# A change to a kernel

A Trainium2 kernel in raw Bass. Each change is traced through the code before it is run; then its result is given, and at the end why.

## The inputs

From the reference program:

~~~python
D_MODEL = 1024
BATCH = 1
SEQ = 512
DEPTH = 1
DIFF_HEADS = 4
DIFF_QK_DIM = 64
DIFF_V_DIM = 2 * DIFF_QK_DIM
DIFF_WIDTH = DIFF_HEADS * DIFF_V_DIM
MOBA_HEADS = 8
MOBA_HEAD_DIM = 64
MOBA_WIDTH = MOBA_HEADS * MOBA_HEAD_DIM
MOBA_BLOCK = 256
MOBA_TOPK = 3
MOBA_Q_CHUNK = 16
MIX_WIDTH = DIFF_WIDTH + MOBA_WIDTH
IN_WIDTH = 4 * DIFF_WIDTH + 4 * MOBA_WIDTH
N_BUCKETS = 32
MAX_DISTANCE = 128
N_BIAS_HEADS = DIFF_HEADS + MOBA_HEADS
Q_BLOCK = 128
NORM_EPS = 1e-6
SUBLN_EPS = 1e-5
NEG = -1e30
kernel_name = "hymba_diff_moba_hybrid"
_drawn_inputs = setup_inputs
def setup_inputs(seed: int = 0) -> dict:
    key = jax.random.key(seed)
    ks = jax.random.split(key, 8)
    x = jax.random.normal(ks[0], (BATCH, SEQ, D_MODEL), jnp.float32)
    norm_pre_g = 1.0 + 0.02 * jax.random.normal(ks[1], (DEPTH, D_MODEL), jnp.float32)
    w_in = jax.random.normal(ks[2], (DEPTH, D_MODEL, IN_WIDTH), jnp.float32) * D_MODEL ** -0.5
    diff_lambda = 0.1 * jax.random.normal(ks[3], (DEPTH, 4, DIFF_QK_DIM), jnp.float32)
    diff_subln_g = 1.0 + 0.02 * jax.random.normal(ks[4], (DEPTH, DIFF_V_DIM), jnp.float32)
    w_out = jax.random.normal(ks[5], (DEPTH, MIX_WIDTH, D_MODEL), jnp.float32) * MIX_WIDTH ** -0.5
    norm_post_g = 1.0 + 0.02 * jax.random.normal(ks[6], (DEPTH, D_MODEL), jnp.float32)
    rel_bias = 0.2 * jax.random.normal(ks[7], (N_BUCKETS, N_BIAS_HEADS), jnp.float32)
    return {"x": x, "norm_pre_g": norm_pre_g, "w_in": w_in, "diff_lambda": diff_lambda,
            "diff_subln_g": diff_subln_g, "w_out": w_out, "norm_post_g": norm_post_g,
            "rel_bias": rel_bias}
def setup_inputs(seed=0):
    import zlib
    import numpy as np
    out = dict(_drawn_inputs(seed))
    spreads = {}
    factors = {'diff_lambda': 8.0, 'diff_subln_g': 4.119, 'norm_post_g': 3.88}
    for name, (base, spread) in spreads.items():
        noise = np.random.default_rng([zlib.crc32(name.encode()), seed]).standard_normal(out[name].shape)
        drawn = base * np.exp(spread * noise) if base else spread * noise
        out[name] = __import__('jax').numpy.asarray(drawn.astype(out[name].dtype))
    for name, factor in factors.items():
        out[name] = (out[name] * factor).astype(out[name].dtype)
    return out
~~~

## The kernel

This version passes the check below. Parts that the changes do not touch are left out, as marked.

~~~python
import math
from contextlib import ExitStack
import concourse.bass as bass
from concourse import mybir
def bass_hymba_diff_moba_layer(
    nc: bass.Bass,
    x: bass.AP,
    norm_pre_g: bass.AP,
    w_in: bass.AP,
    diff_lambda: bass.AP,
    diff_subln_g: bass.AP,
    w_out: bass.AP,
    norm_post_g: bass.AP,
    rel_bias: bass.AP,
    out: bass.AP,
):
    fp32 = mybir.dt.float32
    fp16 = mybir.dt.float16
    ALU = mybir.AluOpType
    ACT = mybir.ActivationFunctionType
    P = 128
    SEQ, DM = x.shape[1], x.shape[2]
    TILES = SEQ // P
    KT = DM // P
    WIDTH = SEQ
    DH = 64
    CHUNKS = WIDTH // P
    DIFF_HEADS = 4
    HEADS = rel_bias.shape[1]
    BUCKETS = rel_bias.shape[0]
    MAX_DISTANCE = 128
    NORM_EPS, SUBLN_EPS = 1e-6, 1e-5
    LAMBDA_INIT = 0.8 - 0.6 * math.exp(-0.3 * 0)
    MASKED = -3e38
    W_SCALE = 64.0
    Q_SCALE = DH ** -0.5 / W_SCALE
    U_SCALE = 1.0 / W_SCALE
    ROOT_MEAN = DM ** -0.5
    GATE_SCALE = 2.0 * W_SCALE
    D = WIDTH
    GROUPS = [("v", 0, 2 * D), ("q", 0, 0), ("k", 0, D), ("q", 1, 4 * D), ("k", 1, 5 * D), ("v", 1, 6 * D),
              ("g", 1, 7 * D), ("g", 0, 3 * D)]
    GROUP = {(kind, region): g for g, (kind, region, _) in enumerate(GROUPS)}
    IN_UNITS = len(GROUPS) * TILES
    Y_UNITS = 2 * TILES
    UNITS = IN_UNITS + Y_UNITS
    QUARTERS = 4 * (len(GROUPS) + 2)
    FIRST = [("v", 0, t) for t in range(TILES)] + [("q", 0, 0), ("q", 0, 1), ("k", 0, 0)]
    ORDER = FIRST + [("k", 0, 1), ("q", 0, 2), ("q", 0, 3), ("k", 0, 2), ("k", 0, 3)]
# ... lines 50 to 52 left out
    UNIT = {name: u for u, name in enumerate(ORDER)}
    FIRST_UNITS = len(FIRST)
    def unit_of(u):
        kind, region, i = ORDER[u]
        return kind, region, i, len(GROUPS) + region if kind == "y" else GROUP[kind, region]
    LAST_OF_GROUP = [max(u for u in range(UNITS) if unit_of(u)[3] == g) for g in range(len(GROUPS) + 2)]
    STEPS = [(0, t, c) for c in range(CHUNKS) for t in (3, 0, 2, 1)]
    STEPS += [(1, t, c) for t in range(TILES) for c in range(CHUNKS)]
    NSTEP = len(STEPS)
    SLOTS = NSTEP + 2
    HALF = NSTEP // 2
    MORE = [0, 1, 2, 4, 6, 8, 10, 12, 14, 20] + list(range(24, 32))
    shares = [(2, 2) if j in MORE else (2, 1) for j in range(SLOTS)]
    quarters = iter((u, q) for u in range(FIRST_UNITS, UNITS) for q in range(4))
    FILL = [tuple([next(quarters) for _ in range(n)] for n in share) for share in shares]
    FILL_END = [[u for part in FILL[j] for u, q in part if q == 3] for j in range(SLOTS)]
    WARM_UP = 8
    STORE_SLOT = {32: 0, 33: 1}
    STRIPS_SLOT = {3: 0, 4: 1, 10: 2, 13: 3}
    GPOST_SLOT = 6
    LAST_UNIT = UNITS - 1
    FILL_LAST = [uq for uq in quarters if uq[0] < LAST_UNIT]
    FILL_LAST.sort(key=lambda uq: (uq[0] == LAST_UNIT - 1) * (1 + uq[1] // 2))
    LAST_PARTS = [slice(0, WIDTH), slice(WIDTH, 3 * WIDTH // 2), slice(3 * WIDTH // 2, DM)]
    HALF_COLS = [slice(0, WIDTH // 2), slice(WIDTH // 2, WIDTH)]
    LAST_UNITS = [u for u, q in FILL_LAST if q == 3]
    SPLIT_AT_UNIT = [[], [4, 5], [6], [7], [8, 9], [10, 11], [12, 13]]
    SPLIT_SLOTS = [0, 1] + list(range(4, 12)) + list(range(13, 29))
    SPLIT_IN_SLOT = [[14 + n for n, slot in enumerate(SPLIT_SLOTS) if slot == j] for j in range(SLOTS)]
    TURN_ORDER = [(t, half) for t in range(TILES) for half in range(2)]
    TURN_SLOT = {26: [(0, 0), (0, 1)], 27: [(1, 0), (1, 1)], 30: [(2, 0), (2, 1)], 33: [(3, 0)]}
    HALVES_SLOT = {i: i + 1 if i < NSTEP - 1 else i for i in range(NSTEP)}
    POST_SLOT = {(r, n): r * HALF + 4 * n + 5 for r in range(2) for n in range(4)}
    HT_COUNT = {1: 1, 0: 2}
    BANK = 512
    BATCHES = [[0, 1], [2, 3], [4, 5, 6], [7, 8, 9], [10, 11], [12, 13, 14], [15, 16, 17, 18, 19, 20],
               [21, 22, 23], [24, 25], [26, 27], [28, 29], [30, 31]]
    BATCH_AT = {batch[0]: batch for batch in BATCHES}
    BATCH_OF = {i: batch for batch in BATCHES for i in batch}
    def score_places():
        where = {}
        for batch in BATCHES:
            free = [BANK] * 4
            for i in sorted(batch, key=lambda i: -STEPS[i][1]):
                n = (STEPS[i][1] + 1) * P
                for m in range(2):
                    bank = next(b for b in (2 * m, 2 * m + 1) if free[b] >= n)
                    where[i, m] = (bank, BANK - free[bank])
                    free[bank] -= n
        return where
    SCORE_AT = score_places()
    def place(i):
        r, t, c = STEPS[i]
        return c * TILES + t if r == 0 else i
    def p_blocks(i):
        r, t, _ = STEPS[i]
        return (1 + r) * (t + 1)
# ... lines 110 to 113 left out
    ROW = SEQ + P
    bias_rows = nc.dram_tensor("bias_rows", (HEADS, ROW), fp32, kind="Internal")
    def strip_view(lo, hi):
        return bass.AP(tensor=bias_rows, offset=lo * ROW, ap=[[1, P], [ROW, hi - lo], [1, SEQ]])
    def first_distance(b):
        exact = BUCKETS // 2
        if b <= exact:
            return b
        return next(n for n in range(exact, SEQ + 1)
                    if n == SEQ or min(exact + int(math.log(n / exact) / math.log(MAX_DISTANCE / exact)
                                                   * (BUCKETS - exact)), BUCKETS - 1) >= b)
    ctx = ExitStack()
    with ctx:
        def sb(name, shape, dt=fp32):
            return ctx.enter_context(nc.sbuf_tensor(name, shape, dt))
        def sem(name):
            return ctx.enter_context(nc.semaphore(name))
# ... lines 131 to 136 left out
        y_sb = area[:, 2 * DM:4 * DM].rearrange("p (b d) -> p b d", b=2)
        stage = sb("stage", [P, 4, 2 * WIDTH])
# ... lines 139 to 181 left out
        y_rstd = sb("y_rstd", [P, TILES])
# ... lines 183 to 185 left out
        unit_ps = ctx.enter_context(nc.psum_tensor("unit_ps", [P, 2, 512], fp32))
        score_ps = ctx.enter_context(nc.psum_tensor("score_ps", [P, 4, 512], fp32))
        o_ps = ctx.enter_context(nc.psum_tensor("o_ps", [P, 2, 512], fp32))
        warm = gates[:, 1, 2, 0:P]
        x_first = gates[:, 1, 0:2, :].rearrange("p t (k s) -> p (t k) s", s=P)
        def x_columns(t):
            return score_ps[:, 2 * t:2 * t + 2, :].rearrange("p b (k s) -> p (b k) s", s=P)
        def x_half_rows(t):
            return x_halves[:, t - 2, :, :]
        x_loaded = [sem(f"x_loaded{t}") for t in range(TILES)]
# ... lines 196 to 204 left out
        w_loaded = [sem(f"w_loaded{i}") for i in range(4)]
        xres_loaded = [sem(f"xres_loaded{t}") for t in range(TILES)]
        stored = [sem(f"stored{i}") for i in range(2)]
        stored_last = sem("stored_last")
# ... lines 209 to 250 left out
        sub_scaled = sem("sub_scaled")
        gate_silu = sem("gate_silu")
        diff_gated = sem("diff_gated")
        gated = sem("gated")
        a_hi_ready = sem("a_hi_ready")
        a_split = sem("a_split")
        a_turned = [sem(f"a_turned{i}") for i in range(2)]
        y_weighted = sem("y_weighted")
        y_squared = sem("y_squared")
        y_part_ready = sem("y_part_ready")
        y_most_ready = sem("y_most_ready")
        last_half_done = [sem(f"last_half_done{i}") for i in range(2)]
        y_mean = sem("y_mean")
        y_rstd_ready = sem("y_rstd_ready")
        y_ready = sem("y_ready")
        diff_normed = sem("diff_normed")
        block = ctx.enter_context(nc.Block())
        @block.sync
        def _(sp):
            def load_quarter(n):
                if n >= 4:
                    sp.wait_ge(split_lo, n - 3)
                if 4 <= n < 7:
                    sp.wait_ge(first_read, n - 3)
                elif n == 7:
                    sp.wait_ge(unit_done, 1)
                g, k = n // 4, 2 * (n % 4)
                if g < len(GROUPS):
                    col = GROUPS[g][2]
                    src = w_in_v[:, k:k + 2, col:col + WIDTH]
                else:
                    col = (g - len(GROUPS)) * WIDTH
                    src = w_out_v[:, k:k + 2, col:col + WIDTH]
                sp.dma_start(stage[:, n % 4, :].rearrange("p (k n) -> p k n", k=2), src)\
                    .then_inc(w_loaded[n % 4], 16)
            def turn_probs(i):
                n = p_blocks(i)
                if i >= 2:
                    sp.wait_ge(values_done, i - 1)
                sp.wait_ge(p_split, i + 1)
                sp.dma_start_transpose(pt[:, i % 2, 0:2 * n, :], p_halves[:, i % 2, 0:2 * n * P])\
                    .then_inc(p_turned[i % 2], 16)
            def turn_a(t, half):
                n = TURN_ORDER.index((t, half))
                if t >= 2:
                    sp.wait_ge(unit_done, UNIT["y", 1, t - 2] + 1)
                sp.wait_ge(a_split, n + 1)
                sp.dma_start_transpose(at[t % 2][:, 8 * half:8 * half + 8, :], a_halves[half])\
                    .then_inc(a_turned[half], 16)
            def store_rows(t):
                sp.wait_ge(y_ready, t + 1)
                sp.dma_start(out_v[t], y_sb[:, t % 2, :]).then_inc(stored[t % 2], 16)
            def turn_x(t, h):
                sp.wait_ge(xn_lo_ready if h else xn_hi_ready, t - 1)
                sp.dma_start_transpose(ht[:, h, :, t * P:(t + 1) * P], x_half_rows(t)[:, h, :])\
                    .then_inc(x_turned[t - 2][h], 16)
            def load_x(t):
                sp.dma_start(x_sb[:, t, :], x_v[t]).then_inc(x_loaded[t], 16)
            load_x(0)
            load_quarter(0)
            load_quarter(1)
            load_x(1)
            load_quarter(2)
            load_quarter(3)
            load_x(2)
            load_x(3)
            with nc.allow_non_contiguous_dma(reason="32 x 12 table, transposed once"):
                sp.dma_start(rel_t, rel_bias.rearrange("b h -> h b")).then_inc(rel_loaded, 16)
            load_quarter(4)
            load_quarter(5)
            for h in range(2):
                turn_x(2, h)
            turn_x(3, 0)
            load_quarter(6)
            turn_x(3, 1)
            load_quarter(7)
            load_quarter(8)
            sp.dma_start(lam_in[:, :, :], diff_lambda[0].partition_broadcast(P)).then_inc(lam_loaded, 16)
            load_quarter(9)
            sp.wait_ge(row_built, 1)
            sp.dma_start(bias_rows.ap(), row_sb).then_inc(rows_stored, 16)
            load_quarter(10)
            load_quarter(11)
            sp.wait_ge(rows_stored, 16)
            sp.dma_start(strips[:, 0:DIFF_HEADS, :], strip_view(0, DIFF_HEADS)).then_inc(strips_loaded[0], 16)
            for n in range(12, 18):
                load_quarter(n)
            sp.dma_start(subln[:, :], diff_subln_g[0].partition_broadcast(P)).then_inc(subln_loaded, 16)
            for j in range(SLOTS):
# ... lines 340 to 342 left out
                for n in SPLIT_IN_SLOT[j - 1] if j else []:
                    if n + 4 < QUARTERS:
                        load_quarter(n + 4)
                    else:
                        t = n + 4 - QUARTERS
                        sp.wait_ge(split_lo, n + 1)
                        sp.dma_start(stage[:, t, :], x_v[t]).then_inc(xres_loaded[t], 16)
                if j in STRIPS_SLOT:
                    lo = DIFF_HEADS + 2 * STRIPS_SLOT[j]
                    sp.dma_start(strips[:, lo:lo + 2, :], strip_view(lo, lo + 2)).then_inc(strips_loaded[1], 16)
                if j == GPOST_SLOT:
                    sp.wait_ge(g_turned, 1)
                    sp.dma_start(g_row[:, :], norm_post_g[0].partition_broadcast(P)).then_inc(gpost_loaded, 16)
                for t, half in TURN_SLOT.get(j, []):
                    turn_a(t, half)
                if j in STORE_SLOT:
                    store_rows(STORE_SLOT[j])
            turn_a(TILES - 1, 1)
            store_rows(TILES - 2)
            for part, cols in enumerate(LAST_PARTS):
                sp.wait_ge(y_ready, TILES + part)
                sp.dma_start(out_v[TILES - 1][:, cols], y_sb[:, (TILES - 1) % 2, cols]).then_inc(stored_last, 16)
            sp.wait_ge(stored[0], 16 * 2)
            sp.wait_ge(stored[1], 16)
            sp.wait_ge(stored_last, 16 * len(LAST_PARTS))
        @block.gpsimd
        def _(pool):
            nc.gpsimd.memset(ident[:, :], 0.0).then_inc(ident_zero, 1)
            nc.gpsimd.memset(minus_half[:, :], -0.5).then_inc(consts_ready, 1)
            pool.wait_ge(ident_zero, 1)
            nc.gpsimd.affine_select(out=ident[:, :], in_=ident[:, :], compare_op=ALU.not_equal, fill=1.0,
                                    base=0, pattern=[[-1, P]], channel_multiplier=1).then_inc(consts_ready, 1)
            pool.wait_ge(consts_ready, 2)
            for t in range(TILES):
                pool.wait_ge(x_mean, t + 1)
                nc.gpsimd.tensor_tensor(x_rstd[:, t:t + 1], x_ms[:, t:t + 1], minus_half[:, 0:1],
                                        ALU.pow).then_inc(x_rstd_ready, 1)
                if t == 0:
                    pool.wait_ge(x_rstd_ready, 1)
                    nc.gpsimd.tensor_scalar(first_scale[:, :], x_rstd[:, 0:1], U_SCALE, 1.0, ALU.mult,
                                            ALU.mult).then_inc(first_scale_ready, 1)
            nc.gpsimd.memset(row_sb[:, 0:P - 1], MASKED).then_inc(row_masked, 1)
            pool.wait_ge(rel_loaded, 16)
            for b in range(BUCKETS):
                lo = first_distance(b)
                hi = first_distance(b + 1) if b + 1 < BUCKETS else SEQ + 1
                last = nc.gpsimd.tensor_copy(row_sb[:, P - 1 + lo:P - 1 + hi],
                                             rel_t[:, b:b + 1].to_broadcast([HEADS, hi - lo]))
                if b == BUCKETS - 1:
                    last.then_inc(row_built, 1)
            pool.wait_ge(subln_loaded, 16)
            keep = (1.0 - LAMBDA_INIT) ** 2
            for c in range(DIFF_HEADS):
                pool.wait_ge(sub_squared, TILES * (c + 1))
                nc.gpsimd.tensor_scalar(sub_ms[:, c, :], sub_sq[:, c, :], 1.0 / (2 * DH * keep),
                                        SUBLN_EPS / keep, ALU.mult, ALU.add).then_inc(sub_mean, 1)
                pool.wait_ge(sub_mean, c + 1)
                nc.gpsimd.tensor_tensor(sub_rstd[:, c, :], sub_ms[:, c, :], minus_half[:, :],
                                        ALU.pow).then_inc(sub_rstd_ready, 1)
                pool.wait_ge(sub_rstd_ready, c + 1)
                rows = gates[:, 0, :, c * P:(c + 1) * P]
                nc.gpsimd.tensor_tensor(rows, rows, sub_rstd[:, c, :].unsqueeze(2).to_broadcast([P, TILES, P]),
                                        ALU.mult).then_inc(sub_scaled, 1)
                pool.wait_ge(sub_scaled, c + 1)
                nc.gpsimd.tensor_tensor(rows, rows, subln[:, :].unsqueeze(1).to_broadcast([P, TILES, P]),
                                        ALU.mult).then_inc(diff_normed, 1)
            for t in range(TILES):
                i = t
                pool.wait_ge(y_squared, 2 * i + 1)
                nc.gpsimd.tensor_scalar(y_part[:, t:t + 1], y_sq[:, t, 0:1], NORM_EPS * W_SCALE ** 2, 1.0,
                                        ALU.add, ALU.mult).then_inc(y_part_ready, 1)
                pool.wait_ge(y_part_ready, i + 1)
                pool.wait_ge(y_squared, 2 * (i + 1))
                if t < TILES - 1:
                    nc.gpsimd.tensor_tensor(y_ms[:, t:t + 1], y_sq[:, t, 1:2], y_part[:, t:t + 1],
                                            ALU.add).then_inc(y_mean, 1)
                else:
                    nc.gpsimd.tensor_tensor(y_most[:, :], y_sq[:, t, 1:2], y_part[:, t:t + 1],
                                            ALU.add).then_inc(y_most_ready, 1)
                pool.wait_ge(y_mean, i + 1)
                nc.gpsimd.tensor_tensor(y_rstd[:, t:t + 1], y_ms[:, t:t + 1], minus_half[:, 0:1],
                                        ALU.pow).then_inc(y_rstd_ready, 1)
        @block.tensor
        def _(pe):
            def x_transposes(t, ks, done):
                for k in ks:
                    last = nc.tensor.transpose(score_ps[:, 2 * t + k // 4, (k % 4) * P:(k % 4 + 1) * P],
                                               x_sb[:, t, k * P:(k + 1) * P], ident[:, :])
                last.then_inc(done, 1)
            def warm_up(n):
                for _ in range(n):
                    nc.tensor.matmul(unit_ps[:, 1, 0:P], warm, warm, start=True, stop=True)
            def unit_quarter(u, q):
                kind, half, i, g = unit_of(u)
                bank = unit_ps[:, u % 2, :]
                if q == 0:
                    if u >= IN_UNITS + 2:
                        pe.wait_ge(y_weighted, u - 1 - IN_UNITS)
                    elif u >= 2:
                        pe.wait_ge(unit_freed, u - 1)
# ... lines 443 to 452 left out
                for k in (2 * q, 2 * q + 1):
                    wh, wl = w_hi[:, g % 3, k, :], w_lo[:, g % 3, k, :]
                    if kind in "qk":
                        cols = slice(i * P, (i + 1) * P)
                        terms = [(wh[:, cols], ht[:, 0, k, :]), (wh[:, cols], ht[:, 1, k, :]),
                                 (wl[:, cols], ht[:, 0, k, :])]
# ... lines 459 to 470 left out
            def first_quarter(q):
                pe.wait_ge(x_first_ready, q // 2 + 1)
                pe.wait_ge(w_loaded[q], 16)
                for k in (2 * q, 2 * q + 1):
                    cols = slice(k % 2 * WIDTH, (k % 2 + 1) * WIDTH)
                    last = nc.tensor.matmul(unit_ps[:, 0, :], x_first[:, k, :], stage[:, q, cols], start=(k == 0),
                                            stop=(k == KT - 1))
                last.then_inc(first_read if q < 3 else unit_done, 1)
# ... lines 479 to 502 left out
            def scores(i):
# ... lines 504 to 507 left out
                if i in BATCH_AT and i > 0:
                    pe.wait_ge(logits_ready, 2 * i)
                rows = slice(t * P, (t + 1) * P)
                for a, b, first, final in ((q_hi, k_hi, True, False), (q_hi, k_lo, False, False),
                                           (q_lo, k_hi, False, True)):
                    for m in range(2):
                        part = slice(m * DH, (m + 1) * DH)
                        bank, col = SCORE_AT[i, m]
                        last = nc.tensor.matmul(score_ps[:, bank, col:col + n], a[part, ch, rows], b[part, ch, 0:n],
                                                start=first, stop=final)
                if i == BATCH_OF[i][-1]:
                    last.then_inc(score_ready, 1)
            def values(i):
# ... lines 521 to 524 left out
                pe.wait_ge(unit_freed, UNIT["v", r, t] + 1)
                pe.wait_ge(p_turned[i % 2], 16 * (i // 2 + 1))
                width = 2 * DH // (1 + r)
                for m in range(1 + r):
                    col = (c if r else t) * P + m * width
                    lo = r * WIDTH + c * P + m * width
                    src = slice(lo, lo + width)
                    for k in range(t + 1):
                        block = m * (t + 1) + k
                        ph, pl = pt[:, i % 2, block, :], pt[:, i % 2, p_blocks(i) + block, :]
                        for n, (a, b) in enumerate(((ph, v_hi), (ph, v_lo), (pl, v_hi))):
                            last = nc.tensor.matmul(o_ps[:, o % 2, col:col + width], a, b[:, k, src],
                                                    start=(k == 0 and n == 0), stop=(k == t and n == 2))
                last.then_inc(values_done, 1)
            pe.wait_ge(warm_ready, 1)
            warm_up(WARM_UP)
            pe.wait_ge(consts_ready, 2)
            pe.wait_ge(gpre_loaded, 16)
            nc.tensor.transpose(unit_ps[:, 0, 0:KT], g_rows[:, :], ident[0:KT, 0:KT]).then_inc(g_turned, 1)
            pe.wait_ge(x_loaded[0], 16)
            for part in range(2):
                x_transposes(0, range(part * KT // 2, (part + 1) * KT // 2), x_first_turned)
            for q in range(4):
                first_quarter(q)
                if q in (0, 2):
                    t = q // 2
                    pe.wait_ge(xs_ready, t + 1)
                    x_transposes(t, range(KT), xt_ready)
            for u in range(1, TILES):
                late_lower_unit(u)
            for u in range(TILES, FIRST_UNITS):
                for q in range(4):
                    unit_quarter(u, q)
            for j in range(SLOTS):
                if j == 0:
                    for u, q in FILL[0][0]:
                        unit_quarter(u, q)
                for i in BATCH_AT.get(j, ()):
# ... lines 563 to 570 left out
            def last_unit(half, k_half):
                _, region, t, g = unit_of(LAST_UNIT)
                bank = unit_ps[:, LAST_UNIT % 2, :] if half == 0 else score_ps[:, 0, :]
                cols = HALF_COLS[half]
                if k_half == 0:
                    pe.wait_ge(split_lo, QUARTERS)
                    if half == 0:
                        pe.wait_ge(y_weighted, LAST_UNIT - 1 - IN_UNITS)
                    else:
                        pe.wait_ge(logits_ready, 2 * NSTEP)
# ... lines 581 to 587 left out
                if k_half == 1:
                    last.then_inc(last_half_done[half], 1)
            for u, q in FILL_LAST:
                unit_quarter(u, q)
# ... lines 592 to 596 left out
        @block.scalar
        def _(act):
            last_square = []
            def square(dst, src, done, count, scale=ROOT_MEAN):
                if last_square:
                    act.wait_ge(*last_square.pop())
                n = src.shape[-1]
                nc.scalar.activation(junk[:, 0:n], src, ACT.Square, scale=scale, accum_out=dst).then_inc(done, 1)
                last_square.append((done, count))
            def split(n):
                g, k = n // 4, 2 * (n % 4)
                act.wait_ge(w_loaded[n % 4], 16 * (n // 4 + 1))
                if g >= 3:
                    act.wait_ge(unit_done, LAST_OF_GROUP[g - 3] + 1)
                src = stage[:, n % 4, :].rearrange("p (k n) -> p k n", k=2)
                if g < len(GROUPS):
                    if n == 0:
                        act.wait_ge(g_scaled, 1)
                    nc.scalar.activation(w_hi[:, g % 3, k, :], src[:, 0, :], ACT.Copy, scale=g_cols[:, k:k + 1])
                    nc.scalar.activation(w_hi[:, g % 3, k + 1, :], src[:, 1, :], ACT.Copy,
                                         scale=g_cols[:, k + 1:k + 2]).then_inc(split_hi, 1)
                else:
                    nc.scalar.activation(w_hi[:, g % 3, k:k + 2, :], src, ACT.Copy,
                                         scale=W_SCALE).then_inc(split_hi, 1)
            def unit(u):
                kind, r, i, g = unit_of(u)
                act.wait_ge(unit_done, u + 1)
                if kind == "y":
                    square(y_sq[:, i, r:r + 1], unit_ps[:, u % 2, :], y_squared, u - IN_UNITS + 1)
                    return
                src = unit_ps[:, u % 2, :]
                if kind == "g":
                    act.wait_ge(unit_freed, u - 1)
                    act.wait_ge(logits_ready, NSTEP)
                    if r == 0 and i >= 2:
                        act.wait_ge(diff_gated, i - 1)
                    ins = nc.scalar.activation(tanh_sb[:, u % 2, :], src, ACT.Tanh, scale=0.5 * U_SCALE)
                elif u == 0:
                    act.wait_ge(first_scale_ready, 1)
                    ins = nc.scalar.activation(v_hi[:, 0, 0:WIDTH], src, ACT.Copy, scale=first_scale[:, :])
                elif kind == "v":
                    ins = nc.scalar.activation(v_hi[:, i, r * WIDTH:(r + 1) * WIDTH], src, ACT.Copy,
                                               scale=U_SCALE)
                elif kind == "q":
                    ins = nc.scalar.activation(q_hi[:, r * CHUNKS + i, :], src, ACT.Copy, scale=Q_SCALE)
                else:
                    ins = nc.scalar.activation(k_hi[:, r * CHUNKS + i, :], src, ACT.Copy, scale=U_SCALE)
                ins.then_inc(unit_read, 1)
            def x_hi(t):
                act.wait_ge(xt_ready, t + 1)
                nc.scalar.activation(ht[:, 0, :, t * P:(t + 1) * P], x_columns(t), ACT.Copy).then_inc(ht_hi_ready, 1)
            def exps(i):
                r, t, c = STEPS[i]
                n = (t + 1) * P
                for m in range(2):
                    act.wait_ge(logits_ready, 2 * i + m + 1)
                    nc.scalar.activation(probs[:, i % 2, m, 0:n], probs[:, i % 2, m, 0:n], ACT.Exp,
                                         bias=negmax[:, i, m:m + 1], scale=-1.0,
                                         accum_out=sums[:, place(i), m:m + 1]).then_inc(exp_done, 1)
            def p_hi(i):
                r, t, c = STEPS[i]
                n = (t + 1) * P
                if i >= 2:
                    act.wait_ge(p_turned[i % 2], 16 * (i // 2))
                if r == 0:
                    act.wait_ge(combined, i + 1)
                else:
                    act.wait_ge(exp_done, 2 * (i + 1))
                hi = p_halves[:, i % 2, 0:p_blocks(i) * P].rearrange("p (m n) -> p m n", m=1 + r)
                nc.scalar.activation(hi, probs[:, i % 2, 0:1 + r, 0:n], ACT.Copy).then_inc(p_hi_ready, 1)
            def a_hi(t, half):
                n = TURN_ORDER.index((t, half))
                if n >= 2:
                    act.wait_ge(a_turned[half], 16 * (n // 2))
                act.wait_ge(gated if half else diff_gated, t + 1)
                nc.scalar.activation(a_halves[half][:, 0:WIDTH], gates[:, half, t, :], ACT.Copy,
                                     scale=1.0 / GATE_SCALE).then_inc(a_hi_ready, 1)
            def xn_hi(t):
                act.wait_ge(x_rstd_ready, t + 1)
                nc.scalar.activation(x_half_rows(t)[:, 0, :], x_sb[:, t, :], ACT.Copy,
                                     scale=x_rstd[:, t:t + 1]).then_inc(xn_hi_ready, 1)
            def x_square(t):
                act.wait_ge(x_loaded[t], 16)
                square(x_sq[:, t:t + 1], x_sb[:, t, 0:DM // 2], x_squared, t + 1)
            nc.scalar.dma_start(g_rows[:, :], norm_pre_g[0].rearrange("(k p) -> k p", p=P)).then_inc(gpre_loaded, 16)
# ... lines 682 to 693 left out
            for u in range(1, FIRST_UNITS):
# ... lines 695 to 699 left out
                if u == 4:
                    act.wait_ge(lam_dots, 2)
                    nc.scalar.activation(lam_exp[:, :], lam_dot[:, :], ACT.Exp).then_inc(lam_exps, 1)
            for j in range(SLOTS):
# ... lines 704 to 713 left out
                for u in FILL_END[j]:
                    unit(u)
                for (r, c), s in POST_SLOT.items():
                    if s == j - 1 and r == 0:
                        act.wait_ge(o_freed, c + 1)
                        for t in range(TILES):
                            square(sub_sq[:, c, t:t + 1], gates[:, 0, t, c * P:(c + 1) * P], sub_squared,
                                   TILES * c + t + 1, scale=1.0)
            a_hi(TILES - 1, 1)
            for u in LAST_UNITS:
                unit(u)
            act.wait_ge(last_half_done[0], 1)
            square(y_sq[:, TILES - 1, 1:2], unit_ps[:, LAST_UNIT % 2, 0:WIDTH // 2], y_squared, Y_UNITS)
            act.wait_ge(last_half_done[1], 1)
            square(y_sq[:, TILES - 1, 2:3], score_ps[:, 0, 0:WIDTH // 2], y_squared, Y_UNITS + 1)
        @block.vector
        def _(dve):
            def split(n):
                g, k = n // 4, 2 * (n % 4)
                dve.wait_ge(split_hi, n + 1)
                src = stage[:, n % 4, :].rearrange("p (k n) -> p k n", k=2)
                if g < len(GROUPS):
                    nc.vector.scalar_tensor_tensor(w_lo[:, g % 3, k, :], src[:, 0, :], g_cols[:, k:k + 1],
                                                   w_hi[:, g % 3, k, :], ALU.mult, ALU.subtract)
                    nc.vector.scalar_tensor_tensor(w_lo[:, g % 3, k + 1, :], src[:, 1, :],
                                                   g_cols[:, k + 1:k + 2], w_hi[:, g % 3, k + 1, :], ALU.mult,
                                                   ALU.subtract).then_inc(split_lo, 1)
                else:
                    nc.vector.scalar_tensor_tensor(w_lo[:, g % 3, k:k + 2, :], src, W_SCALE,
                                                   w_hi[:, g % 3, k:k + 2, :], ALU.mult,
                                                   ALU.subtract).then_inc(split_lo, 1)
            def unit(u):
                kind, r, i, g = unit_of(u)
                src = unit_ps[:, u % 2, :]
                if kind == "y":
                    dve.wait_ge(y_squared, u - IN_UNITS + 1)
                    if u == IN_UNITS:
                        dve.wait_ge(gpost_loaded, 16)
                    if i >= 2:
                        dve.wait_ge(stored[i % 2], 16)
                    cols = slice(r * WIDTH, (r + 1) * WIDTH)
                    nc.vector.tensor_tensor(y_sb[:, i % 2, cols], src, g_row[:, cols], ALU.mult)\
                        .then_inc(y_weighted, 1)
                    return
                dve.wait_ge(unit_read, u + 1)
                if kind == "g" and r == 0:
                    nc.vector.scalar_tensor_tensor(tanh_sb[:, u % 2, :], tanh_sb[:, u % 2, :], 1.0, src,
                                                   ALU.add, ALU.mult).then_inc(unit_freed, 1)
                    dve.wait_ge(unit_freed, u + 1)
                    dve.wait_ge(diff_normed, DIFF_HEADS)
                    nc.vector.tensor_tensor(gates[:, 0, i, :], gates[:, 0, i, :], tanh_sb[:, u % 2, :],
                                            ALU.mult).then_inc(diff_gated, 1)
                    return
                if kind == "g":
                    ins = nc.vector.scalar_tensor_tensor(gates[:, r, i, :], tanh_sb[:, u % 2, :], 1.0, src,
                                                         ALU.add, ALU.mult)
                else:
                    if kind == "v":
                        hi, lo = (a[:, i, r * WIDTH:(r + 1) * WIDTH] for a in (v_hi, v_lo))
                    elif kind == "q":
                        hi, lo = (a[:, r * CHUNKS + i, :] for a in (q_hi, q_lo))
                    else:
                        hi, lo = (a[:, r * CHUNKS + i, :] for a in (k_hi, k_lo))
                    scale = first_scale[:, :] if u == 0 else Q_SCALE if kind == "q" else U_SCALE
                    ins = nc.vector.scalar_tensor_tensor(lo, src, scale, hi, ALU.mult, ALU.subtract)
                ins.then_inc(unit_freed, 1)
            def x_half_square(t):
                dve.wait_ge(x_loaded[t], 16)
                if t:
                    dve.wait_ge(x_half_squared, t)
                half = x_sb[:, t, DM // 2:]
                nc.vector.tensor_tensor_reduce(out=heads_out[:, :], in0=half, in1=half, scale=1.0 / DM,
                                               scalar=NORM_EPS, op0=ALU.mult, op1=ALU.add,
                                               accum_out=x_half_sq[:, t:t + 1]).then_inc(x_half_squared, 1)
            def x_mean_square(t):
                dve.wait_ge(x_squared, t + 1)
                dve.wait_ge(x_half_squared, t + 1)
                nc.vector.tensor_tensor(x_ms[:, t:t + 1], x_sq[:, t:t + 1], x_half_sq[:, t:t + 1],
                                        ALU.add).then_inc(x_mean, 1)
            def x_norm(t):
                dve.wait_ge(x_rstd_ready, t + 1)
                nc.vector.tensor_scalar(x_sb[:, t, :], x_sb[:, t, :], x_rstd[:, t:t + 1], 1.0,
                                        ALU.mult, ALU.mult).then_inc(xs_ready, 1)
            def x_weigh(part):
                dve.wait_ge(x_first_turned, part + 1)
                ks = slice(part * KT // 2, (part + 1) * KT // 2)
                nc.vector.tensor_tensor(x_first[:, ks, :], x_columns(0)[:, ks, :],
                                        g_cols[:, ks].unsqueeze(2).to_broadcast([P, KT // 2, P]),
                                        ALU.mult).then_inc(x_first_ready, 1)
            def x_lo(t):
                dve.wait_ge(ht_hi_ready, HT_COUNT[t])
                cols = slice(t * P, (t + 1) * P)
                nc.vector.tensor_tensor(ht[:, 1, :, cols], x_columns(t), ht[:, 0, :, cols],
                                        ALU.subtract).then_inc(ht_ready, 1)
            def xn_lo(t):
                dve.wait_ge(xn_hi_ready, t - 1)
                hi, lo = (x_half_rows(t)[:, h, :] for h in range(2))
                nc.vector.scalar_tensor_tensor(lo, x_sb[:, t, :], x_rstd[:, t:t + 1], hi, ALU.mult, ALU.subtract)\
                    .then_inc(xn_lo_ready, 1)
            def logits(i):
# ... lines 814 to 819 left out
                if i == HALF:
                    dve.wait_ge(strips_loaded[1], 16 * len(STRIPS_SLOT))
                for m in range(2):
                    h = c if r == 0 else DIFF_HEADS + 2 * c + m
# ... lines 824 to 828 left out
            def normalizers(i):
# ... lines 830 to 833 left out
                if r == 0:
# ... lines 835 to 842 left out
                    nc.vector.scalar_tensor_tensor(p0, p1, ratio[:, i:i + 1], p0, ALU.mult,
                                                   ALU.add).then_inc(combined, 1)
            def p_lo(i):
                r, t, c = STEPS[i]
                n = (t + 1) * P
                dve.wait_ge(p_hi_ready, i + 1)
                hi, lo = (p_halves[:, i % 2, h * p_blocks(i) * P:(h + 1) * p_blocks(i) * P]
                          .rearrange("p (m n) -> p m n", m=1 + r) for h in range(2))
                nc.vector.tensor_tensor(lo, probs[:, i % 2, 0:1 + r, 0:n], hi, ALU.subtract)\
                    .then_inc(p_split, 1)
            def a_lo(t, half):
                dve.wait_ge(a_hi_ready, TURN_ORDER.index((t, half)) + 1)
                dve.wait_ge(gated if half else diff_gated, t + 1)
                nc.vector.scalar_tensor_tensor(a_halves[half][:, WIDTH:2 * WIDTH], gates[:, half, t, :],
                                               1.0 / GATE_SCALE, a_halves[half][:, 0:WIDTH], ALU.mult,
                                               ALU.subtract).then_inc(a_split, 1)
            def head_rows(r, n, dst):
                i0 = r * HALF + 4 * n
                o = i0 // 4
                dve.wait_ge(values_done, i0 + 4)
                dve.wait_ge(rsum_ready, i0 + 4)
                heads = 4 * (1 + r)
                f = rsums[:, i0:i0 + 4, 0] if r == 0 else rsums[:, i0:i0 + 4, :].rearrange("p i m -> p (i m)")
                nc.vector.tensor_tensor(dst, o_ps[:, o % 2, :].rearrange("p (h d) -> p h d", h=heads),
                                        f.unsqueeze(2).to_broadcast([P, heads, WIDTH // heads]),
                                        ALU.mult).then_inc(o_freed, 1)
            def gate_moba(t):
                if t:
                    dve.wait_ge(gated, t)
                head_rows(1, t, heads_out[:, :].rearrange("p (h d) -> p h d", h=2 * CHUNKS))
                dve.wait_ge(o_freed, TILES + t + 1)
                nc.vector.tensor_tensor(gates[:, 1, t, :], heads_out[:, :], gates[:, 1, t, :],
                                        ALU.mult).then_inc(gated, 1)
            def weigh_half(half, src):
                cols = slice(WIDTH + HALF_COLS[half].start, WIDTH + HALF_COLS[half].stop)
                nc.vector.tensor_tensor(y_sb[:, (TILES - 1) % 2, cols], src, g_row[:, cols], ALU.mult)\
                    .then_inc(y_weighted, 1)
            def finish_rows(t):
                i = t
                parts = [slice(0, DM)] if t < TILES - 1 else LAST_PARTS
                dve.wait_ge(y_weighted, 2 * (i + 1) + (t == TILES - 1))
                dve.wait_ge(y_rstd_ready, i + 1)
                dve.wait_ge(xres_loaded[t], 16)
                for cols in parts:
                    nc.vector.scalar_tensor_tensor(y_sb[:, t % 2, cols], y_sb[:, t % 2, cols],
                                                   y_rstd[:, t:t + 1], stage[:, t, cols], ALU.mult,
                                                   ALU.add).then_inc(y_ready, 1)
            nc.vector.memset(warm, 1.0).then_inc(warm_ready, 1)
            x_half_square(0)
            x_mean_square(0)
            dve.wait_ge(g_turned, 1)
            nc.vector.tensor_scalar(g_cols[:, :], unit_ps[:, 0, 0:KT], W_SCALE, 1.0, ALU.mult,
                                    ALU.mult).then_inc(g_scaled, 1)
            dve.wait_ge(g_scaled, 1)
            x_weigh(0)
            x_weigh(1)
            x_norm(0)
            split(0)
            x_half_square(1)
            x_mean_square(1)
            split(1)
            x_norm(1)
            split(2)
            x_half_square(2)
            x_mean_square(2)
            split(3)
            x_lo(1)
            x_half_square(3)
            x_mean_square(3)
            xn_lo(2)
            unit(0)
            xn_lo(3)
            for u in range(1, FIRST_UNITS):
# ... lines 916 to 920 left out
                if u == 3:
                    dve.wait_ge(lam_loaded, 16)
                    dve.wait_ge(x_half_squared, TILES)
                    for i in range(2):
                        nc.vector.tensor_tensor_reduce(out=heads_out[:, i * DH:(i + 1) * DH],
                                                       in0=lam_in[:, 2 * i, :], in1=lam_in[:, 2 * i + 1, :],
                                                       scale=1.0, scalar=0.0, op0=ALU.mult, op1=ALU.add,
                                                       accum_out=lam_dot[:, i:i + 1]).then_inc(lam_dots, 1)
                if u == 4:
# ... lines 930 to 948 left out
                for (r, n), s in POST_SLOT.items():
                    if s == j - 1 and r == 0:
                        head_rows(0, n, gates[:, 0, :, n * P:(n + 1) * P])
                for t in range(TILES - 1):
                    if UNIT["y", 1, t] in (FILL_END[j - 1] if j else []):
                        finish_rows(t)
                for n in SPLIT_IN_SLOT[j]:
                    split(n)
                for u in FILL_END[j]:
                    unit(u)
            a_lo(TILES - 1, 1)
            for u in LAST_UNITS:
                unit(u)
                if u == UNIT["y", 1, TILES - 2]:
                    finish_rows(TILES - 2)
            dve.wait_ge(y_squared, Y_UNITS)
            weigh_half(0, unit_ps[:, LAST_UNIT % 2, 0:WIDTH // 2])
            dve.wait_ge(y_most_ready, 1)
            dve.wait_ge(y_squared, Y_UNITS + 1)
            nc.vector.tensor_tensor(y_ms[:, TILES - 1:TILES], y_sq[:, TILES - 1, 2:3], y_most[:, :],
                                    ALU.add).then_inc(y_mean, 1)
            weigh_half(1, score_ps[:, 0, 0:WIDTH // 2])
            finish_rows(TILES - 1)
_INS = ["x", "norm_pre_g", "w_in", "diff_lambda", "diff_subln_g", "w_out", "norm_post_g", "rel_bias"]
def kernel(**inputs):
    import numpy as _np
    import concourse.bacc as _bacc
    from concourse import mybir as _mybir
    from concourse.bass_utils import run_bass_kernel_spmd as _run
    nc = _bacc.Bacc("TRN2", target_bir_lowering=False, num_devices=1)
    arrays, args = {}, []
    for name in _INS:
        a = _np.ascontiguousarray(inputs[name])
        arrays[f"in_{name}_dram"] = a
        args.append(nc.dram_tensor(f"in_{name}_dram", a.shape, _mybir.dt.from_np(a.dtype),
                                   kind="ExternalInput").ap())
    shape = arrays["in_x_dram"].shape
    args.append(nc.dram_tensor("out_dram", shape, _mybir.dt.float32, kind="ExternalOutput").ap())
    bass_hymba_diff_moba_layer(nc, *args)
    r = _run(nc, [arrays], core_ids=[0])
    return r.results[0]["out_dram"]
~~~

## The check

Each version is built for the chip and then run in the instruction-level simulator with its race detector on. The run must end, and the outputs must be finite and agree with the reference within bounds. A version can fail by a data race, a semaphore race, a deadlock, NaN or inf, wrong values, a read of memory that it has not written, or a refusal by the build. The simulator fills memory that was never written with NaN and refuses most reads of bytes that still belong to an earlier tile.

## Change 1, to the kernel above

~~~diff
--- before.py
+++ after.py
@@ -66,15 +66,17 @@
     quarters = iter((u, q) for u in range(FIRST_UNITS, UNITS) for q in range(4))
     FILL = [tuple([next(quarters) for _ in range(n)] for n in share) for share in shares]
     FILL_END = [[u for part in FILL[j] for u, q in part if q == 3] for j in range(SLOTS)]
-    WARM_UP = 8
+    WARM_UP = [5, 1, 1]
     STORE_SLOT = {32: 0, 33: 1}
     STRIPS_SLOT = {3: 0, 4: 1, 10: 2, 13: 3}
     GPOST_SLOT = 6
     LAST_UNIT = UNITS - 1
     FILL_LAST = [uq for uq in quarters if uq[0] < LAST_UNIT]
     FILL_LAST.sort(key=lambda uq: (uq[0] == LAST_UNIT - 1) * (1 + uq[1] // 2))
-    LAST_PARTS = [slice(0, WIDTH), slice(WIDTH, 3 * WIDTH // 2), slice(3 * WIDTH // 2, DM)]
     HALF_COLS = [slice(0, WIDTH // 2), slice(WIDTH // 2, WIDTH)]
+    LAST_PARTS = [slice(0, 3 * DM // 8), slice(3 * DM // 8, 3 * DM // 4)]
+    SHARED = slice(3 * DM // 4, DM)
+    LAST_STORES = [LAST_PARTS[0], slice(3 * DM // 8, DM)]
     LAST_UNITS = [u for u, q in FILL_LAST if q == 3]
     SPLIT_AT_UNIT = [[], [4, 5], [6], [7], [8, 9], [10, 11], [12, 13]]
     SPLIT_SLOTS = [0, 1] + list(range(4, 12)) + list(range(13, 29))
@@ -263,6 +265,8 @@
         y_mean = sem("y_mean")
         y_rstd_ready = sem("y_rstd_ready")
         y_ready = sem("y_ready")
+        shared_scaled = sem("shared_scaled")
+        shared_ready = sem("shared_ready")
         diff_normed = sem("diff_normed")
         block = ctx.enter_context(nc.Block())
         @block.sync
@@ -310,14 +314,18 @@
             load_quarter(0)
             load_quarter(1)
             load_x(1)
+            sp.wait_ge(x_loaded[0], 16)
             load_quarter(2)
+            sp.wait_ge(w_loaded[0], 16)
             load_quarter(3)
+            sp.wait_ge(w_loaded[1], 16)
             load_x(2)
+            sp.wait_ge(x_loaded[1], 16)
             load_x(3)
+            load_quarter(4)
+            load_quarter(5)
             with nc.allow_non_contiguous_dma(reason="32 x 12 table, transposed once"):
                 sp.dma_start(rel_t, rel_bias.rearrange("b h -> h b")).then_inc(rel_loaded, 16)
-            load_quarter(4)
-            load_quarter(5)
             for h in range(2):
                 turn_x(2, h)
             turn_x(3, 0)
@@ -359,12 +367,14 @@
                     store_rows(STORE_SLOT[j])
             turn_a(TILES - 1, 1)
             store_rows(TILES - 2)
-            for part, cols in enumerate(LAST_PARTS):
+            for part, cols in enumerate(LAST_STORES):
                 sp.wait_ge(y_ready, TILES + part)
+                if part == 1:
+                    sp.wait_ge(shared_ready, 1)
                 sp.dma_start(out_v[TILES - 1][:, cols], y_sb[:, (TILES - 1) % 2, cols]).then_inc(stored_last, 16)
             sp.wait_ge(stored[0], 16 * 2)
             sp.wait_ge(stored[1], 16)
-            sp.wait_ge(stored_last, 16 * len(LAST_PARTS))
+            sp.wait_ge(stored_last, 16 * 2)
         @block.gpsimd
         def _(pool):
             nc.gpsimd.memset(ident[:, :], 0.0).then_inc(ident_zero, 1)
@@ -422,6 +432,11 @@
                 pool.wait_ge(y_mean, i + 1)
                 nc.gpsimd.tensor_tensor(y_rstd[:, t:t + 1], y_ms[:, t:t + 1], minus_half[:, 0:1],
                                         ALU.pow).then_inc(y_rstd_ready, 1)
+            t = TILES - 1
+            pool.wait_ge(xres_loaded[t], 16)
+            pool.wait_ge(shared_scaled, 1)
+            nc.gpsimd.tensor_tensor(y_sb[:, t % 2, SHARED], y_sb[:, t % 2, SHARED], stage[:, t, SHARED],
+                                    ALU.add).then_inc(shared_ready, 1)
         @block.tensor
         def _(pe):
             def x_transposes(t, ks, done):
@@ -537,13 +552,15 @@
                                                     start=(k == 0 and n == 0), stop=(k == t and n == 2))
                 last.then_inc(values_done, 1)
             pe.wait_ge(warm_ready, 1)
-            warm_up(WARM_UP)
+            warm_up(WARM_UP[0])
             pe.wait_ge(consts_ready, 2)
             pe.wait_ge(gpre_loaded, 16)
             nc.tensor.transpose(unit_ps[:, 0, 0:KT], g_rows[:, :], ident[0:KT, 0:KT]).then_inc(g_turned, 1)
+            warm_up(WARM_UP[1])
             pe.wait_ge(x_loaded[0], 16)
             for part in range(2):
                 x_transposes(0, range(part * KT // 2, (part + 1) * KT // 2), x_first_turned)
+            warm_up(WARM_UP[2])
             for q in range(4):
                 first_quarter(q)
                 if q in (0, 2):
@@ -726,6 +743,10 @@
             square(y_sq[:, TILES - 1, 1:2], unit_ps[:, LAST_UNIT % 2, 0:WIDTH // 2], y_squared, Y_UNITS)
             act.wait_ge(last_half_done[1], 1)
             square(y_sq[:, TILES - 1, 2:3], score_ps[:, 0, 0:WIDTH // 2], y_squared, Y_UNITS + 1)
+            act.wait_ge(y_weighted, Y_UNITS + 1)
+            act.wait_ge(y_rstd_ready, TILES)
+            nc.scalar.activation(y_sb[:, (TILES - 1) % 2, SHARED], y_sb[:, (TILES - 1) % 2, SHARED], ACT.Copy,
+                                 scale=y_rstd[:, TILES - 1:TILES]).then_inc(shared_scaled, 1)
         @block.vector
         def _(dve):
             def split(n):
@@ -888,13 +909,13 @@
                                                    y_rstd[:, t:t + 1], stage[:, t, cols], ALU.mult,
                                                    ALU.add).then_inc(y_ready, 1)
             nc.vector.memset(warm, 1.0).then_inc(warm_ready, 1)
-            x_half_square(0)
-            x_mean_square(0)
             dve.wait_ge(g_turned, 1)
             nc.vector.tensor_scalar(g_cols[:, :], unit_ps[:, 0, 0:KT], W_SCALE, 1.0, ALU.mult,
                                     ALU.mult).then_inc(g_scaled, 1)
+            x_half_square(0)
             dve.wait_ge(g_scaled, 1)
             x_weigh(0)
+            x_mean_square(0)
             x_weigh(1)
             x_norm(0)
             split(0)
@@ -961,13 +982,14 @@
                 unit(u)
                 if u == UNIT["y", 1, TILES - 2]:
                     finish_rows(TILES - 2)
-            dve.wait_ge(y_squared, Y_UNITS)
+            dve.wait_ge(last_half_done[0], 1)
             weigh_half(0, unit_ps[:, LAST_UNIT % 2, 0:WIDTH // 2])
+            dve.wait_ge(last_half_done[1], 1)
+            weigh_half(1, score_ps[:, 0, 0:WIDTH // 2])
             dve.wait_ge(y_most_ready, 1)
             dve.wait_ge(y_squared, Y_UNITS + 1)
             nc.vector.tensor_tensor(y_ms[:, TILES - 1:TILES], y_sq[:, TILES - 1, 2:3], y_most[:, :],
                                     ALU.add).then_inc(y_mean, 1)
-            weigh_half(1, score_ps[:, 0, 0:WIDTH // 2])
             finish_rows(TILES - 1)
 _INS = ["x", "norm_pre_g", "w_in", "diff_lambda", "diff_subln_g", "w_out", "norm_post_g", "rel_bias"]
 def kernel(**inputs):
~~~

### Trace

1. The hunks, in order.
- Constants: `WARM_UP` becomes `[5, 1, 1]`. `LAST_PARTS` becomes columns 0:384 and 384:768, `SHARED` is 768:1024, and `LAST_STORES` is 0:384 and 384:1024.
- Semaphores: `shared_scaled` and `shared_ready` are new.
- SP head: waits on `x_loaded[0]`, `w_loaded[0]`, `w_loaded[1]` and `x_loaded[1]` are added, and the `rel_t` load moves behind quarters 4 and 5.
- SP tail: two last stores instead of three. The second also waits for `shared_ready`.
- Pool tail: an add on `y_sb[:, 1, 768:1024]` with `stage[:, 3, 768:1024]`.
- PE: warm-up matmuls into `unit_ps` bank 1 are spread over three places.
- ACT tail: a scaled Copy in place on `y_sb[:, 1, 768:1024]`.
- DVE head: `x_half_square(0)` and `x_mean_square(0)` move later.
- DVE tail: `weigh_half` waits for `last_half_done` instead of `y_squared`, and the second half comes before the `y_ms` add.

2. Warm-up. `warm_up(n)` writes `unit_ps[:, 1, 0:P]`. After the g transpose, DVE may be reading `unit_ps[:, 0, 0:KT]`, which is another bank. The operand `warm` is `gates[:, 1, 2, 0:P]`. `x_first` covers `gates[:, 1, 0:2, :]`, so `x_weigh` does not overwrite it. The body of `late_lower_unit` is left out, but all seven warm-ups precede it on PE, and PE matmuls complete in program order. No consumer waits on a warm-up. The integer use `warm_up(WARM_UP)` is gone and each new call takes one element.

3. Bank 0 reuse. Does `first_quarter(0)` overwrite the turned gains before they are read? It waits for `x_first_ready` 1, from `x_weigh(0)`, which follows `dve.wait_ge(g_scaled, 1)`. That increment belongs to the instruction reading the bank, so the read is finished.

4. DVE head order is now g_cols, half square 0, x_weigh(0), mean square 0, x_weigh(1), x_norm(0). `g_turned` needs only `warm_ready`, `consts_ready` and `gpre_loaded`, none of them behind x. `x_mean_square(0)` needs `x_squared` 1. Could ACT wait for `g_scaled` before its first square? ACT lines around that point are left out, but in the passing version `g_scaled` followed the mean square on DVE, so such an order would already have deadlocked. Nothing ACT could have used before that square has become unavailable: `x_half_squared` 1 still precedes the mean square, and its only new predecessors are the g_cols work before the half square and `x_weigh(0)` before the mean square. `x_weigh(0)` needs `x_first_turned` 1, which needs `x_loaded[0]` and constants.

5. In-place `x_norm(0)`. Its readers are the raw transposes, DVE's half square and ACT's square. `x_weigh(1)` waited for `x_first_turned` 2, so both transposes are finished. `x_rstd_ready` 1 follows `x_mean` 1, which waited for both squares. `x_half_square(1)` waits for `x_half_squared` 1 before it rewrites `heads_out`, so the scratch output is ordered too.

6. SP head. The first DMAs are x0, quarters 0 and 1, x1. The wait for `x_loaded[0]` has its DMA issued. Quarter 2 follows, then `w_loaded[0]` 16, quarter 3, `w_loaded[1]` 16, x2, `x_loaded[1]` 16, x3. Every awaited DMA was issued earlier and has no reader dependency. On `w_loaded[0]` the next DMA is quarter 4, issued after the wait, so two DMAs never share that semaphore in flight here.

7. Moving `rel_t`. Quarter 4 waits for `split_lo` 1 and `first_read` 1; quarter 5 for 2 and 2. Does either need `rel_loaded`? Pool waits for it only after all four `x_rstd` instructions, and `split(0)` and `split(1)` need `g_scaled` 1, `x_first_turned` 2, `x_rstd_ready` 1, means and quarters already issued, none of them behind that wait. PE's `first_quarter(1)` needs `xs_ready` 1, from `x_norm(0)`. No printed cycle closes through the table load.

8. Final counts. `UNITS` is 40 and `LAST_UNIT` is 39. Seven ordinary y units give `y_weighted` 7; two halves give 9. ACT waits for `Y_UNITS + 1`, or 9. DVE's `finish_rows(3)` also waits for 9. `y_ready` has 3 from rows 0 to 2, then 4 and 5 from the two parts. SP waits for 4, then 5 plus `shared_ready` 1. Two stores add 32 to `stored_last`, matching `16 * 2`. Their columns cover 0:1024 once.

9. Is there a circular wait in the tail? The body of `last_unit` is partly left out. Printed: half 0 waits for `y_weighted` 6 and half 1 for `logits_ready` 64, both earlier. DVE weighs each half after `last_half_done`. ACT squares both halves before it waits for `y_weighted` 9. Pool sees `y_squared` 8 and raises `y_most_ready`. DVE sees that and `y_squared` 9 and raises `y_mean` 4, then Pool raises `y_rstd_ready` 4. ACT scales, then Pool adds. The chain ends.

10. Shared columns. `HALF_COLS[1]` is 256:512, so `weigh_half(1)` writes 768:1024, exactly what `SHARED` names. ACT's read and write follow `y_weighted` 9. Pool follows ACT by `shared_scaled`. DVE's `finish_rows(3)` touches only 0:768. SP's first store reads 0:384 and its second waits for both producers. The residual is ready through `pool.wait_ge(xres_loaded[t], 16)`. Slot 1's older row 1 store was awaited by unit y,0,3 with `stored[1]` 16. The arithmetic is (y · rstd) + x, the same as the DVE form.

11. Legality. The Pool operands are fp32 SBUF of shape [128, 256], and Pool touches no PSUM. ACT's scale `y_rstd[:, 3:4]` is a [P, 1] SBUF operand of the kind `xn_hi` uses. Both new names exist before the blocks.

12. The removed waits. `dve.wait_ge(y_squared, Y_UNITS)` made ACT's read of `unit_ps` bank 1 finish before DVE read it. Now both engines start on `last_half_done[0]` and read columns 0:256 of bank 1 together. `score_ps` bank 0 gets the same treatment for half 1. Is the data at risk? Both instructions only read PSUM, their SBUF destinations differ (`junk`/`y_sq` against `y_sb`), and PE's writes to each half finish before its `last_half_done`. No printed PE instruction writes either bank afterwards. As a data dependency there is no conflict.

13. As a bank rule there is one. The Trainium skill, under PSUM bank collisions, states that ScalarE and VectorE reads of one bank and quadrant at the same time raise `PSUM_COLLISION`, reads against reads included, and can return wrong data. On silicon this is a real hazard. Whether the check's race detector treats an unordered read pair as a conflict is not shown by the printed lines. The earlier y path ordered DVE behind ACT, but PE reuses those banks on `y_weighted` alone, so that chain was needed for reuse and says nothing about read pairs. This stays open.

14. The `y_ms` add keeps both its waits: `y_most_ready` 1 covers `y_most`, and `y_squared` 9 covers `y_sq[:, 3, 2:3]`. Moving `weigh_half(1)` ahead removes no order that `finish_rows` needs, because `finish_rows` waits for all nine weighings.

15. Weighing. Counts, columns, producers and termination all close. The riskiest new access is DVE's read of `unit_ps[:, 1, 0:256]` beside ACT's square. `dve.wait_ge(last_half_done[0], 1)` orders it after PE, and only a checker that counts two reads of a bank would object. The likely result is a pass, with a bank conflict at the two tail reads as the main alternative.

Verdict before the run: it passes the check (chance of passing: 66 in 100).

### Result

The version failed with a data race.

~~~text
PsumBankConflict: PSUM bank conflict (core 0): Activation READ(unit_ps) and the earlier DVE READ(unit_ps) both use PSUM bank 1, partitions 0-31, and nothing orders them: the earlier instruction is DVE instruction #390 and engine Activation is only synchronized with DVE instructions through #387.
Prior Instruction I-3696 : DVE TensorTensor wait:S[last_half_done0]>=1 out=[dt.float32@area_set+3584:[[4096, 128], [1, 256]]] in=[dt.float32@unit_ps_set+512:[[1024, 128], [1, 256]], dt.float32@g_row_set+512:[[1024, 128], [1, 256]]] op=AluOpType.mult  update:S[y_weighted]++1
Current Instruction I-3009 : ACT Activation wait:S[y_squared]>=7 out=[dt.float16@junk_set:[[1024, 128], [1, 256]], dt.float32@y_sq_set+10:[[12, 128], [1, 1]]] in=[dt.float32@unit_ps_set+512:[[1024, 128], [1, 256]], 0, 0.03125, 0] func=ActivationFunctionType.Square  update:S[y_squared]++1
~~~

## Trying a fix

Steps 12 and 13 found this fault. DVE's `weigh_half(0)`, #390 (`last_half_done0` >= 1), and ACT's half 0 square (`y_squared` >= 7) read `unit_ps` bank 1 unordered. ACT knows DVE through #387. Half 1 repeats it on `score_ps` bank 0; `y_squared` 8 and 9 must order both.

~~~diff
--- before.py
+++ after.py
@@ -983,7 +983,7 @@
                 if u == UNIT["y", 1, TILES - 2]:
                     finish_rows(TILES - 2)
-            dve.wait_ge(last_half_done[0], 1)
+            dve.wait_ge(y_squared, Y_UNITS)
             weigh_half(0, unit_ps[:, LAST_UNIT % 2, 0:WIDTH // 2])
-            dve.wait_ge(last_half_done[1], 1)
+            dve.wait_ge(y_squared, Y_UNITS + 1)
             weigh_half(1, score_ps[:, 0, 0:WIDTH // 2])
             dve.wait_ge(y_most_ready, 1)
~~~

Seven ordinary squares and the two halves give `y_squared` 8 and 9, so each DVE read follows ACT's read of the same bank, and PE's write before it. Neither square waits for a half's weighing, so no cycle forms, and `y_weighted` still reaches 9. The later wait for 9 becomes redundant. The remaining risk is a hidden fault in the new shared tail or reordered head, whose printed orders and counts close. Chance of passing: 88 in 100.

The patched version passed the check.

The run confirms the order of both pairs for the check; the patched version was not run on a chip. The patch cures the fault: each DVE read now follows ACT's completed read of the same bank. It gives up only the overlap of those reads and keeps `weigh_half(1, ...)` ahead of the `y_ms` add. The message names only the pair on `unit_ps` bank 1; the pair on `score_ps` bank 0 is read from the printed code. No hunk was tested alone.

## Why change 1 failed

The rule that decides the case, from the Trainium skill's PSUM page and applied by the check, is that two engines may not access one bank and quadrant at once, read against read included. Before the change, DVE's waits for `y_squared` at `Y_UNITS` and `Y_UNITS + 1` kept each pair apart. A chip can be harmed too: overlapping reads raise `PSUM_COLLISION` and mostly return wrong data.

The trace in hindsight. Step 12 found the exact pair, but its close, "As a data dependency there is no conflict", tested the wrong rule. Step 13 then cited the right rule and left it open, and step 15 discounted it with "only a checker that counts two reads of a bank would object".

Step 13 also argued that the DVE-behind-ACT chain was needed for bank reuse "and says nothing about read pairs". That does not carry over to the tail: step 12 itself noted that no printed PE instruction writes either bank afterwards, yet the passing code waited for `y_squared` at `Y_UNITS` before half 0 and at `Y_UNITS + 1` before half 1. DVE reads nothing of ACT's for the weighing, and `last_half_done` alone would have placed it behind PE. What the wait at `Y_UNITS` adds to that, by the printed lines, is the order between the two reads. The wait at `Y_UNITS + 1` does the same for half 1 and also guards the `y_ms` add's read of `y_sq`. The patched version puts both counts back in front of the weighings. The counts of steps 8 and 14 hold.

To carry over. When a change drops or replaces a wait that ordered two engines' accesses to PSUM, check whether they can now use the same bank and quadrant together. On trn2 two reads by ScalarE and VectorE collide if they overlap there, even with no write involved, and the check refuses such a pair when nothing orders it.
